# Thinning cross-engine semaphore waits in the hybrid attention/SSD encoder: reloads, chunk-score staging, output stores, PSUM bank reuse

A Trainium2 kernel in raw Bass, reviewed for correctness before it was run.

## The reference

~~~python
import math
import jax, jax.numpy as jnp
from jax import lax
import numpy as np
D_MODEL = 2048
BATCH = 1
SEQ = 512
DEPTH = 1
DEC_BATCH = 1
DEC_SEQ = 256
PAST_LEN = 128
ATTN_HEADS = 16
ATTN_HEAD_DIM = 128
ATTN_WIDTH = ATTN_HEADS * ATTN_HEAD_DIM
DILATED_PATTERNS = ((128, 1), (512, 4), (2048, 16))
N_BUCKETS = 32
BUCKET_MAX_DIST = 1024
SSM_HEADS = 32
SSM_HEAD_DIM = 64
SSM_WIDTH = SSM_HEADS * SSM_HEAD_DIM
SSM_GROUPS = 4
SSM_HEADS_PER_GROUP = SSM_HEADS // SSM_GROUPS
SSM_STATE = 128
CONV_WIDTH = 5
CHUNK = 128
CONV_CH = SSM_WIDTH + 2 * SSM_GROUPS * SSM_STATE
MIX_WIDTH = ATTN_WIDTH + SSM_WIDTH
IN_COLS = 4 * ATTN_WIDTH + SSM_WIDTH + CONV_CH + 2 * SSM_HEADS
EPS = 1e-6
kernel_name = "hybrid_dilated_attn_ssd_encoder"
def rmsnorm(x, g):
    xf = x.astype(jnp.float32)
    y = xf * lax.rsqrt(jnp.mean(xf * xf, axis=-1, keepdims=True) + EPS)
    return (y * g.astype(jnp.float32)).astype(x.dtype)
def t5_bucket(rel):
    nb = N_BUCKETS // 2
    max_exact = nb // 2
    ret = jnp.where(rel > 0, nb, 0)
    n = jnp.abs(rel)
    nf = jnp.maximum(n, 1).astype(jnp.float32)
    large = max_exact + (jnp.log(nf / max_exact) / math.log(BUCKET_MAX_DIST / max_exact)
                         * (nb - max_exact)).astype(jnp.int32)
    large = jnp.minimum(large, nb - 1)
    return ret + jnp.where(n < max_exact, n, large)
def banded_attention(q, k, v, bias, radius):
    bq, n, h, dh = q.shape
    nb = -(-n // radius)
    extra = nb * radius - n
    qb = jnp.pad(q, ((0, 0), (0, extra), (0, 0), (0, 0))).reshape(bq, nb, radius, h, dh)
    def neighbours(t):
        tb = jnp.pad(t, ((0, 0), (radius, extra + radius), (0, 0), (0, 0))).reshape(bq, nb + 2, radius, h, dh)
        return jnp.concatenate([tb[:, :-2], tb[:, 1:-1], tb[:, 2:]], axis=2)
    kb, vb = neighbours(k), neighbours(v)
    s = jnp.einsum("bnqhd,bnkhd->bnhqk", qb, kb, preferred_element_type=jnp.float32) * (1.0 / math.sqrt(dh))
    s = s + bias[None, None]
    qi = jnp.arange(radius)[:, None]
    kj = jnp.arange(3 * radius)[None, :]
    rel = kj - radius - qi
    key_pos = jnp.arange(nb)[:, None, None] * radius + kj[None] - radius
    valid = (jnp.abs(rel) <= radius)[None] & (key_pos >= 0) & (key_pos < n)
    s = jnp.where(valid[None, :, None], s, -jnp.inf)
    m = jnp.max(s, axis=-1, keepdims=True)
    p = jnp.exp(s - m)
    l = jnp.sum(p, axis=-1, keepdims=True)
    o = jnp.einsum("bnhqk,bnkhd->bnqhd", p, vb.astype(jnp.float32)) / jnp.swapaxes(l, 2, 3)
    lse = jnp.swapaxes(m + jnp.log(l), 2, 3)[..., 0]
    o = o.reshape(bq, nb * radius, h, dh)[:, :n]
    lse = lse.reshape(bq, nb * radius, h)[:, :n]
    return o, lse
def dilated_attention(q, k, v, rel_table):
    b, L, h, dh = q.shape
    outs, lses = [], []
    for window, dil in DILATED_PATTERNS:
        r = window // (2 * dil)
        n = L // dil
        def split(t):
            return t.reshape(b, n, dil, h, dh).transpose(0, 2, 1, 3, 4).reshape(b * dil, n, h, dh)
        rel = jnp.arange(3 * r)[None, :] - r - jnp.arange(r)[:, None]
        bias = rel_table[t5_bucket(rel * dil)].transpose(2, 0, 1).astype(jnp.float32)
        o, lse = banded_attention(split(q), split(k), split(v), bias, r)
        outs.append(o.reshape(b, dil, n, h, dh).transpose(0, 2, 1, 3, 4).reshape(b, L, h, dh))
        lses.append(lse.reshape(b, dil, n, h).transpose(0, 2, 1, 3).reshape(b, L, h))
    w = jax.nn.softmax(jnp.stack(lses, axis=0), axis=0)
    return jnp.einsum("pblh,pblhd->blhd", w, jnp.stack(outs, axis=0))
def ssd_scan(x, dt, a, bmat, cmat):
    b, L, g, hg, p = x.shape
    n = bmat.shape[-1]
    nc = L // CHUNK
    x = x.astype(jnp.float32)
    dt = dt.astype(jnp.float32)
    xc = (x * dt[..., None]).reshape(b, nc, CHUNK, g, hg, p)
    adt = (dt * a.astype(jnp.float32)).reshape(b, nc, CHUNK, g, hg)
    bc = bmat.astype(jnp.float32).reshape(b, nc, CHUNK, g, n)
    cc = cmat.astype(jnp.float32).reshape(b, nc, CHUNK, g, n)
    a_cs = jnp.cumsum(adt, axis=2)
    seg = a_cs[:, :, :, None] - a_cs[:, :, None, :]
    causal = jnp.tril(jnp.ones((CHUNK, CHUNK), dtype=bool))[None, None, :, :, None, None]
    decay = jnp.exp(jnp.where(causal, seg, -jnp.inf))
    cb = jnp.einsum("bclgn,bcsgn->bclsg", cc, bc)
    y_diag = jnp.einsum("bclsg,bclsgh,bcsghp->bclghp", cb, decay, xc)
    decay_states = jnp.exp(a_cs[:, :, -1:] - a_cs)
    states = jnp.einsum("bclgn,bclgh,bclghp->bcghpn", bc, decay_states, xc)
    chunk_decay = jnp.exp(a_cs[:, :, -1])
    def step(hstate, inp):
        s_c, d_c = inp
        return hstate * d_c[..., None, None] + s_c, hstate
    h0 = jnp.zeros((b, g, hg, p, n), jnp.float32)
    _, prev = lax.scan(step, h0, (jnp.moveaxis(states, 1, 0), jnp.moveaxis(chunk_decay, 1, 0)))
    prev = jnp.moveaxis(prev, 0, 1)
    y_off = jnp.einsum("bclgn,bcghpn,bclgh->bclghp", cc, prev, jnp.exp(a_cs))
    return (y_diag + y_off).reshape(b, L, g, hg, p)
def ssd_branch(z, xbc, dt_raw, conv_w, conv_b, dt_bias_f, dt_bias_b, a_log_f, a_log_b, d_skip, norm_g):
    b, L, _ = xbc.shape
    half = CONV_WIDTH // 2
    conv = lax.conv_general_dilated(xbc, conv_w[:, None, :], window_strides=(1,), padding=[(half, half)],
                                    dimension_numbers=("NWC", "WIO", "NWC"), feature_group_count=CONV_CH)
    xbc = jax.nn.silu(conv + conv_b)
    xs, bm, cm = jnp.split(xbc, [SSM_WIDTH, SSM_WIDTH + SSM_GROUPS * SSM_STATE], axis=-1)
    xs = xs.reshape(b, L, SSM_GROUPS, SSM_HEADS_PER_GROUP, SSM_HEAD_DIM)
    bm = bm.reshape(b, L, SSM_GROUPS, SSM_STATE)
    cm = cm.reshape(b, L, SSM_GROUPS, SSM_STATE)
    gh = (b, L, SSM_GROUPS, SSM_HEADS_PER_GROUP)
    dt_f = jax.nn.softplus((dt_raw[..., :SSM_HEADS] + dt_bias_f).astype(jnp.float32)).reshape(gh)
    dt_b = jax.nn.softplus((dt_raw[..., SSM_HEADS:] + dt_bias_b).astype(jnp.float32)).reshape(gh)
    a_f = -jnp.exp(a_log_f.astype(jnp.float32)).reshape(SSM_GROUPS, SSM_HEADS_PER_GROUP)
    a_b = -jnp.exp(a_log_b.astype(jnp.float32)).reshape(SSM_GROUPS, SSM_HEADS_PER_GROUP)
    y_f = ssd_scan(xs, dt_f, a_f, bm, cm)
    y_b = ssd_scan(xs[:, ::-1], dt_b[:, ::-1], a_b, bm[:, ::-1], cm[:, ::-1])[:, ::-1]
    y = y_f + y_b + d_skip.reshape(SSM_GROUPS, SSM_HEADS_PER_GROUP)[..., None] * xs
    y = y.reshape(b, L, SSM_WIDTH) * jax.nn.silu(z)
    y = rmsnorm(y.reshape(b, L, SSM_GROUPS, SSM_WIDTH // SSM_GROUPS), norm_g.reshape(SSM_GROUPS, -1))
    return y.reshape(b, L, SSM_WIDTH)
def hybrid_layer(x, pre_norm_g, w_in, rel_bias_table, attn_norm_g, conv_w, conv_b, dt_bias_fwd, dt_bias_bwd,
                 a_log_fwd, a_log_bwd, d_skip, ssm_norm_g, w_out, post_norm_g):
    b, L, _ = x.shape
    h = rmsnorm(x, pre_norm_g)
    proj = h @ w_in
    cuts = [ATTN_WIDTH, 2 * ATTN_WIDTH, 3 * ATTN_WIDTH, 4 * ATTN_WIDTH, 4 * ATTN_WIDTH + SSM_WIDTH,
            4 * ATTN_WIDTH + SSM_WIDTH + CONV_CH]
    q, k, v, z_attn, z_ssm, xbc, dt_raw = jnp.split(proj, cuts, axis=-1)
    hs = (b, L, ATTN_HEADS, ATTN_HEAD_DIM)
    o = dilated_attention(q.reshape(hs), k.reshape(hs), v.reshape(hs), rel_bias_table)
    attn_out = rmsnorm(o.reshape(b, L, ATTN_WIDTH), attn_norm_g) * jax.nn.silu(z_attn)
    ssm_out = ssd_branch(z_ssm, xbc, dt_raw, conv_w, conv_b, dt_bias_fwd, dt_bias_bwd, a_log_fwd, a_log_bwd,
                         d_skip, ssm_norm_g)
    mix = jnp.concatenate([attn_out.astype(x.dtype), ssm_out.astype(x.dtype)], axis=-1) @ w_out
    return (x + rmsnorm(mix, post_norm_g)).astype(x.dtype)
def setup_inputs(seed: int = 0) -> dict:
    key = jax.random.key(seed)
    ks = jax.random.split(key, 16)
    f32 = jnp.float32
    dt0 = jnp.exp(jax.random.uniform(ks[8], (DEPTH, SSM_HEADS), f32) * (math.log(0.1) - math.log(0.001))
                  + math.log(0.001))
    dt1 = jnp.exp(jax.random.uniform(ks[9], (DEPTH, SSM_HEADS), f32) * (math.log(0.1) - math.log(0.001))
                  + math.log(0.001))
    return {
        "x_prompt": jax.random.normal(ks[0], (BATCH, SEQ, D_MODEL), f32),
        "x_sample": jax.random.normal(ks[1], (DEC_BATCH, DEC_SEQ, D_MODEL), f32),
        "pre_norm_g": 1.0 + 0.1 * jax.random.normal(ks[2], (DEPTH, D_MODEL), f32),
        "w_in": jax.random.normal(ks[3], (DEPTH, D_MODEL, IN_COLS), f32) * D_MODEL ** -0.5,
        "rel_bias_table": 0.5 * jax.random.normal(ks[4], (N_BUCKETS, ATTN_HEADS), f32),
        "attn_norm_g": 1.0 + 0.1 * jax.random.normal(ks[5], (DEPTH, ATTN_WIDTH), f32),
        "conv_w": jax.random.normal(ks[6], (DEPTH, CONV_WIDTH, CONV_CH), f32) * CONV_WIDTH ** -0.5,
        "conv_b": 0.02 * jax.random.normal(ks[7], (DEPTH, CONV_CH), f32),
        "dt_bias_fwd": dt0 + jnp.log(-jnp.expm1(-dt0)),
        "dt_bias_bwd": dt1 + jnp.log(-jnp.expm1(-dt1)),
        "a_log_fwd": jnp.log(jax.random.uniform(ks[10], (DEPTH, SSM_HEADS), f32, 1.0, 16.0)),
        "a_log_bwd": jnp.log(jax.random.uniform(ks[11], (DEPTH, SSM_HEADS), f32, 1.0, 16.0)),
        "d_skip": 1.0 + 0.1 * jax.random.normal(ks[12], (DEPTH, SSM_HEADS), f32),
        "ssm_norm_g": 1.0 + 0.1 * jax.random.normal(ks[13], (DEPTH, SSM_WIDTH), f32),
        "w_out": jax.random.normal(ks[14], (DEPTH, MIX_WIDTH, D_MODEL), f32) * MIX_WIDTH ** -0.5,
        "post_norm_g": 1.0 + 0.1 * jax.random.normal(ks[15], (DEPTH, D_MODEL), f32),
    }
def reference(x_prompt, x_sample, pre_norm_g, w_in, rel_bias_table, attn_norm_g, conv_w, conv_b, dt_bias_fwd,
              dt_bias_bwd, a_log_fwd, a_log_bwd, d_skip, ssm_norm_g, w_out, post_norm_g):
    y_prompt = x_prompt
    y_sample = x_sample
    for i in range(DEPTH):
        y_prompt = hybrid_layer(y_prompt, pre_norm_g[i], w_in[i], rel_bias_table, attn_norm_g[i], conv_w[i],
                                conv_b[i], dt_bias_fwd[i], dt_bias_bwd[i], a_log_fwd[i], a_log_bwd[i], d_skip[i],
                                ssm_norm_g[i], w_out[i], post_norm_g[i])
        y_sample = hybrid_layer(y_sample, pre_norm_g[i], w_in[i], rel_bias_table, attn_norm_g[i], conv_w[i],
                                conv_b[i], dt_bias_fwd[i], dt_bias_bwd[i], a_log_fwd[i], a_log_bwd[i], d_skip[i],
                                ssm_norm_g[i], w_out[i], post_norm_g[i])
    return (y_prompt, y_sample)
_drawn_inputs = setup_inputs
def setup_inputs(seed=0):
    import zlib
    import numpy as np
    out = dict(_drawn_inputs(seed))
    spreads = {}
    factors = {'conv_b': 2.956}
    for name, (base, spread) in spreads.items():
        noise = np.random.default_rng([zlib.crc32(name.encode()), seed]).standard_normal(out[name].shape)
        drawn = base * np.exp(spread * noise) if base else spread * noise
        out[name] = __import__('jax').numpy.asarray(drawn.astype(out[name].dtype))
    for name, factor in factors.items():
        out[name] = (out[name] * factor).astype(out[name].dtype)
    return out
~~~

## The kernel before

This version passed the check below.

Parts that the change does not touch are left out, as marked.

~~~python
import math
from contextlib import ExitStack
import numpy as np
import concourse.bass as bass
from concourse import mybir
P = 128
D_MODEL = 2048
SEQ, DEC_SEQ = 512, 256
T = SEQ + DEC_SEQ
HEADS, HEAD_DIM = 16, 128
WINDOWS = ((128, 1), (512, 4), (2048, 16))
N_BUCKETS, BUCKET_MAX_DIST = 32, 1024
SSM_HEADS, SSM_GROUPS = 32, 4
CONV_W = 5
EPS = 1e-6
NEG = -1e30
KT = D_MODEL // P
TT = T // P
PCH = SEQ // P
HALF_T = T // 2
KC = 4
NCH = KT // KC
SSM_TILES = 16
COL_Q, COL_K, COL_V, COL_ZA, COL_ZS, COL_XS, COL_B, COL_C, COL_DT = (
    0, 2048, 4096, 6144, 8192, 10240, 12288, 12800, 13312)
LOOP_COLS = (COL_V, COL_Q, COL_K, COL_ZA, COL_XS, COL_ZS)
V, Q, K, ZA, XS, ZS = range(6)
TILES = len(LOOP_COLS)
PRO_TILES = 2 * SSM_GROUPS + 1
PRO_CHUNKS = PRO_TILES * NCH
IT_CHUNKS = TILES * NCH
STRIP = SEQ + 3 * P
BROW = 1024
RUNS = []
# ... lines 35 to 40 left out
PAIRS = sum(r[3] for r in RUNS)
GRP = 4
STEPS = 32 // GRP
STEP_GROUPS = (4, 5, 6, 7, 0, 1, 2, 3)
NB = 4
NBW = D_MODEL // NB
UNITS = STEPS * NB
DVE_PER_PASS = 28
# ... lines 49 to 65 left out
def encoder(nc, x_prompt, x_sample, pre_g, w_in, rel_table, attn_g, conv_w, conv_b, dtb_f, dtb_b,
# ... lines 67 to 69 left out
    ALU, ACT, AX = mybir.AluOpType, mybir.ActivationFunctionType, mybir.AxisListType
    ds = bass.ds
    ctx = ExitStack()
    with ctx:
        def sb(name, shape, dt=f32):
            return ctx.enter_context(nc.sbuf_tensor(name, shape, dt))
        def sem(name):
            return ctx.enter_context(nc.semaphore(name))
# ... lines 78 to 104 left out
        XW = T + 8
# ... lines 106 to 140 left out
        MG = GRP * T
        m_hi = [h_hi[:, i * MG:(i + 1) * MG] for i in range(2)]
        m_lo = [h_lo[:, i * MG:(i + 1) * MG] for i in range(2)]
        WG = GRP * NBW
# ... lines 145 to 155 left out
        ps = ctx.enter_context(nc.psum_tensor("ps", [P, 8, 512], f32))
# ... lines 157 to 169 left out
        bc_conved, bc_silu, pcb_ready, pcb_read, cb_stored = (sem(n) for n in (
            "bc_conved", "bc_silu", "pcb_ready", "pcb_read", "cb_stored"))
        dt_out, dtt_ready, dt_exp_arg, dt_exp, a_exp, adt_ready = (sem(n) for n in (
            "dt_out", "dtt_ready", "dt_exp_arg", "dt_exp", "a_exp", "adt_ready"))
# ... lines 174 to 177 left out
        scores_ready, sscores_ready, pt_ready, pts_ready, pv_ready, vt_ready = (sem(n) for n in (
            "scores_ready", "sscores_ready", "pt_ready", "pts_ready", "pv_ready", "vt_ready"))
        biased, negmax, probs_exp, normed, pt_out_act, pt_out_dve, pts_out = (sem(n) for n in (
            "biased", "negmax", "probs_exp", "normed", "pt_out_act", "pt_out_dve", "pts_out"))
        o_out, o_sq, att_gated, ua_stored, vt_out = (sem(n) for n in (
            "o_out", "o_sq", "att_gated", "ua_stored", "vt_out"))
        conved, xs_silu, xt_ready, xt_out, xsc_done, decay_arg, decay_exp, wmat_done = (sem(n) for n in (
            "conved", "xs_silu", "xt_ready", "xt_out", "xsc_done", "decay_arg", "decay_exp", "wmat_done"))
        off_ready, off_read, diag_ready, y_gated, ys_stored = (sem(n) for n in (
            "off_ready", "off_read", "diag_ready", "y_gated", "ys_stored"))
        dve_seq = sem("dve_seq")
        u_in, w2_in = sem("u_in"), [sem(f"w2_in{i}") for i in range(2)]
        g_in = sem("g_in")
        usq_done, m_hi_done, m_lo_done, w2_hi_done, w2_lo_done = (sem(n) for n in (
            "usq_done", "m_hi_done", "m_lo_done", "w2_hi_done", "w2_lo_done"))
        ssum_ready, stat_ready, stat_read, r_root, r_ready, part_ready, acc_added = (sem(n) for n in (
            "ssum_ready", "stat_ready", "stat_read", "r_root", "r_ready", "part_ready", "acc_added"))
        xb_in = [sem(f"xb_in{i}") for i in range(3)]
        fin_sq, fin_ms, fin_root, fin_done, y_out = (sem(n) for n in (
# ... lines 197 to 203 left out
        def _(sp):
# ... lines 205 to 216 left out
            def load_w(n, col, c, width=P, waited=False):
                src = w_rows[:, c * KC:(c + 1) * KC, ds(col, width)]
                if not waited and (not isinstance(n, int) or n >= NCH):
                    sp.wait_ge(w_lo_done, n - NCH + 1)
                sp.dma_start(w_raw[:, c, :].rearrange("p (k n) -> p k n", k=KC)[:, :, 0:width], src
# ... lines 222 to 228 left out
            sp.wait_ge(brow_out, 16)
            sp.dma_start(strip_scr, bass.AP(brow_scr.tensor, P - 1, [[BROW, HEADS], [-1, P], [1, STRIP]])
                         ).then_inc(strip_out, 16)
            sp.wait_ge(xt_done, KT)
# ... lines 233 to 237 left out
                             ).then_inc(row_in, 16)
            with sp.Fori(1, SSM_GROUPS) as g:
                gcol = sp.snap(g * P)
                for j, base in enumerate((COL_B, COL_C)):
                    for c in range(NCH):
                        load_w(2 * NCH * g + NCH * j + c, gcol + base, c)
            for c in range(NCH):
                load_w(2 * NCH * SSM_GROUPS + c, COL_DT, c, width=64)
            def reload(a):
                sp.wait_ge(diag_ready, 2 * a)
                sp.wait_ge(off_read, 2 * a)
                sp.wait_ge(wmat_done, a)
                sp.dma_start(decay.rearrange("p (d n) -> p d n", d=2),
                             loc_scr.rearrange("(d h) t -> d (h t)", d=2)[:, ds(a * 2 * T, 2 * T)]
                             .partition_broadcast(P)).then_inc(decay_in, 16)
                for h in range(2):
                    sp.dma_start(er[64 * h:64 * h + 64, :].rearrange("p (d n) -> p d n", d=2),
                                 er_scr.rearrange("(d h) t -> d (h t)", d=2)[:, ds(a * 2 * T + h * T, T)]
                                 .partition_broadcast(64)).then_inc(er_in, 16)
            def load_cb(a):
                sp.dma_start(cb, cb_scr[ds((a // 4) * P, P), :]).then_inc(cb_in, 16)
            def load_strip(i):
                sp.wait_ge(biased, 6 * i)
                sp.dma_start(strip, strip_scr[ds(i * P, P), :]).then_inc(strip_in, 16)
            def iteration(i, a):
                for m in range(IT_CHUNKS):
                    j, c = divmod(m, NCH)
                    if m == NCH and a is not None:
                        sp.wait_ge(w_lo_done, chunk_of(i, m) - NCH + 1)
                        load_cb(a)
                        load_w(chunk_of(i, m), i * P + LOOP_COLS[j], c, waited=True)
                    else:
                        load_w(chunk_of(i, m), i * P + LOOP_COLS[j], c)
                    if m == 3 and a is not None:
                        reload(a)
                    if m == 15:
                        load_strip(i)
            for m in range(16):
                j, c = divmod(m, NCH)
                load_w(chunk_of(0, m), LOOP_COLS[j], c)
            sp.wait_ge(strip_out, 16)
            load_strip(0)
            for m in range(16, IT_CHUNKS):
                j, c = divmod(m, NCH)
                load_w(chunk_of(0, m), LOOP_COLS[j], c)
            sp.wait_ge(rows_stored, 32)
            sp.wait_ge(cb_stored, 16 * SSM_GROUPS)
            with sp.Fori(0, HEADS - 1) as a:
                iteration(a + 1, a)
            reload(HEADS - 1)
            load_cb(HEADS - 1)
            sp.wait_ge(ua_stored, 16 * HEADS)
            sp.wait_ge(ys_stored, 16 * SSM_TILES)
            def load_u(s):
                if s:
                    sp.wait_ge(m_lo_done, GRP * s)
                    sp.wait_ge(ssum_ready, s)
                g0 = STEP_GROUPS[s] * GRP
                sp.dma_start(u_raw.rearrange("p (k t) -> p k t", k=GRP),
                             u_scr[g0 * P:(g0 + GRP) * P, :].rearrange("(k p) t -> p k t", p=P)).then_inc(u_in, 16)
# ... lines 298 to 324 left out
        def _(pe):
# ... lines 326 to 336 left out
            for k in range(KT):
# ... lines 338 to 342 left out
                last.then_inc(xt_done, 1)
            def gemm_half(n, tile, parity, half):
                if half == 0 and (not isinstance(tile, int) or tile >= 2):
                    pe.wait_ge(tile_out, tile - 1)
                for c in (2 * half, 2 * half + 1):
                    pe.wait_ge(w_lo_done, n + c + 1)
# ... lines 349 to 356 left out
                                    start=(k == 0 and p == 0), stop=(k == KT - 1 and p == 2))
                                if k == KT - 1 and p == 2 and b == 1:
                                    last.then_inc(tile_done, 1)
                                    last = None
                    if last is not None:
                        last.then_inc(w_used, 1)
            def cb_prompt(g):
                pe.wait_ge(bc_silu, 2 * g + 2)
                for sc in range(PCH):
                    if sc == 0:
                        pe.wait_ge(pcb_read, 5 * g)
                    nc.tensor.matmul(ps[:, 4 + sc, :], bcT[0][:, sc * P:(sc + 1) * P], bcT[1][:, 0:SEQ],
                                     start=True, stop=True).then_inc(pcb_ready, 1)
            def cb_sample(g):
                pe.wait_ge(pcb_read, 5 * g + 1)
                for q in range(2):
                    last = nc.tensor.matmul(ps[:, 4, q * DEC_SEQ:(q + 1) * DEC_SEQ],
                                            bcT[0][:, SEQ + q * P:SEQ + (q + 1) * P], bcT[1][:, SEQ:T],
                                            start=True, stop=True)
                last.then_inc(pcb_ready, 1)
            def bc_tiles(g, post):
                for half in range(4):
                    gemm_half(2 * NCH * g + NCH * (half // 2), 2 * g + half // 2, half // 2, half % 2)
                    if post is not None and half == 2:
                        cb_prompt(post)
                    if post is not None and half == 3:
                        cb_sample(post)
            pe.wait_ge(h_lo_done, KT)
            bc_tiles(0, None)
# ... lines 386 to 391 left out
            def dt_transposes():
                pe.wait_ge(dt_out, 1)
                pe.wait_ge(pcb_read, 5 * (SSM_GROUPS - 1) + 2)
                for c in range(TT):
                    last = nc.tensor.transpose(ps[:, 5, c * 64:(c + 1) * 64], dtT[:, c * P:(c + 1) * P],
                                               ident[0:64, 0:64])
                last.then_inc(dtt_ready, 1)
            def dt_cumulate():
                pe.wait_ge(adt_ready, 1)
                pe.wait_ge(pcb_read, 5 * SSM_GROUPS)
                adt3 = adt.rearrange("p (c n) -> p c n", c=TT)
                loc3 = ps[:, 4, 0:W6].rearrange("p (c n) -> p c n", c=TT)
# ... lines 404 to 415 left out
                for d, lc, sc0, n, pair0 in RUNS:
                    for q in range(n):
                        sc = sc0 + q
                        out = ps[:, 7, (pair0 + q) * 32:(pair0 + q + 1) * 32]
                        mids = range(sc + 1, lc) if d == 0 else range(lc + 1, sc)
                        last = nc.tensor.matmul(out, tri_strict[d], adt3[:, sc, 32 * d:32 * d + 32],
                                                start=True, stop=(len(mids) == 0))
                        for m in mids:
                            last = nc.tensor.matmul(out, ones, adt3[:, m, 32 * d:32 * d + 32],
                                                    start=False, stop=(m == mids[-1]))
                last.then_inc(cum_ready, 1)
            def slot(s, a, i):
                if a is not None and s == 0:
                    pe.wait_ge(tile_out, PRO_TILES + TILES * a + K + 1)
                    pe.wait_ge(vt_out, 2 * a + 2)
                    pe.wait_ge(y_gated, a)
                    for t in range(PCH):
                        nc.tensor.matmul(ps[:, 4 + t, :], qT[:, t * P:(t + 1) * P], kT[:, 0:SEQ],
                                         start=True, stop=True).then_inc(scores_ready, 1)
                if a is not None and s == 1:
                    pe.wait_ge(biased, 6 * a + 1)
                    for t in range(2):
                        last = nc.tensor.matmul(ps[:, 4, t * DEC_SEQ:(t + 1) * DEC_SEQ],
                                                qT[:, SEQ + t * P:SEQ + (t + 1) * P], kT[:, SEQ:T],
                                                start=True, stop=True)
                    last.then_inc(sscores_ready, 1)
                if a is not None and s == 2:
                    pe.wait_ge(normed, 6 * a + 4)
                    pe.wait_ge(biased, 6 * a + 6)
                    for b in range(PCH):
                        for t in range(PCH):
# ... lines 447 to 495 left out
                if a is not None and s == 9:
                    pe.wait_ge(off_read, 2 * a + 1)
                    pe.wait_ge(wmat_done, a + 1)
                    for c in range(TT):
                        b, o = (5, c) if c < PCH else (6, c - PCH)
                        for h in range(2):
                            last = nc.tensor.matmul(
                                ps[64 * h:64 * h + 64, b, o * P:(o + 1) * P],
                                x_tok[:, c * P + 64 * h:c * P + 64 * h + 64],
                                decay[:, h * T + c * P:h * T + (c + 1) * P], start=True, stop=True)
                        if c in (PCH - 1, TT - 1):
                            last.then_inc(diag_ready, 1)
                if i is not None and s == 10:
                    pe.wait_ge(tile_out, tile_of(i, V) + 1)
                    if a is not None:
                        pe.wait_ge(off_read, 2 * a + 2)
                    else:
                        pe.wait_ge(coef_exp, 1)
                        pe.wait_ge(loc_read, 1)
                    for half, bank in ((0, 7), (1, 4)):
                        for q in range(3):
                            c = 3 * half + q
# ... lines 518 to 529 left out
            iteration(0, None)
            with pe.Fori(0, HEADS - 1) as a:
                iteration(a + 1, a)
            for s in range(2 * TILES):
                slot(s, HEADS - 1, None)
            with pe.Fori(0, STEPS // 2) as pair:
                for par in range(2):
                    step = pair * 2 + par
                    pe.wait_ge(ssum_ready, step + 1)
                    pe.wait_ge(stat_read, step)
                    for t in range(TT):
                        last = nc.tensor.matmul(ps[:, 6, t:t + 1], ssum[:, t * P:(t + 1) * P], ones[:, 0:1],
                                                start=True, stop=True)
                    last.then_inc(stat_ready, 1)
                    pe.wait_ge(m_lo_done, GRP * step + GRP)
                    for nb in range(NB):
                        unit = pair * (2 * NB) + (par * NB + nb)
                        pe.wait_ge(w2_lo_done, unit + 1)
                        for t in range(TT):
# ... lines 549 to 557 left out
        def _(act):
# ... lines 559 to 565 left out
            for h in range(2):
                act.dma_start(skip_cols[64 * h:64 * h + 64, :],
                              d_skip[0].rearrange("(t h) -> h t", h=2)[h:h + 1, :].partition_broadcast(64)
                              .rearrange("p a b -> p (a b)"), allow_slow_non_contiguous=True).then_inc(small_in, 16)
            def split_hi(n, c, tile):
                act.wait_ge(w_in_s[c], 16 * tile + 16)
                if not isinstance(n, int) or n >= NCH:
                    if c == NCH - 1:
                        act.wait_ge(tile_done, tile)
                    else:
                        act.wait_ge(w_used, tile * (NCH - 1) + (c + 2 - NCH))
                nc.scalar.activation(w_hi[:, c, :], w_raw[:, c, :], ACT.Copy).then_inc(w_hi_done, 1)
            def tile_ready(tile):
                act.wait_ge(tile_done, tile + 1)
            def tile_into(tile, parity, dst, func=ACT.Copy, scale=1.0):
                nc.scalar.activation(dst.rearrange("p (b t) -> p b t", b=2),
                                     ps[:, 2 * parity:2 * parity + 2, 0:HALF_T], func, scale=scale
                                     ).then_inc(tile_out, 1)
            def tile_padded(parity, dst):
                nc.scalar.activation(dst[:, 2:2 + HALF_T], ps[:, 2 * parity, 0:HALF_T], ACT.Copy)
                nc.scalar.activation(dst[:, 2 + HALF_T:2 + SEQ], ps[:, 2 * parity + 1, 0:SEQ - HALF_T], ACT.Copy)
                nc.scalar.activation(dst[:, 6 + SEQ:6 + T], ps[:, 2 * parity + 1, SEQ - HALF_T:HALF_T], ACT.Copy
                                     ).then_inc(tile_out, 1)
            def silu(dst, src, done):
                nc.scalar.activation(dst[:, 0:SEQ], src[:, 0:SEQ], ACT.Silu)
# ... lines 591 to 599 left out
            def bc_steps(g, post):
                for s in range(4):
                    for m in (2 * s + 4, 2 * s + 5):
                        split_hi(2 * NCH * g + m, m % NCH, 2 * g + m // NCH)
                    if s == 1:
                        tile_ready(2 * g)
                        if post is not None:
                            act.wait_ge(bc_conved, 2 * post + 1)
                        else:
                            act.wait_ge(pads, 2)
                        tile_padded(0, bc_raw[0])
                        if post is not None:
                            act.wait_ge(pcb_ready, 5 * post)
                            silu(bcT[0], bc_conv[0], bc_silu)
                            act.wait_ge(bc_conved, 2 * post + 2)
                            silu(bcT[1], bc_conv[1], bc_silu)
                    if s == 3:
                        tile_ready(2 * g + 1)
                        tile_padded(1, bc_raw[1])
                        if post is not None:
                            store_cb(post)
            def store_cb(g):
                act.wait_ge(pcb_read, 5 * g + 5)
                act.dma_start(cb_scr[ds(g * P, P), :], cb).then_inc(cb_stored, 16)
            bc_steps(0, None)
            with act.Fori(0, SSM_GROUPS - 1) as g:
                bc_steps(g + 1, g)
            last = SSM_GROUPS - 1
            dt_n = 2 * NCH * SSM_GROUPS
            for s in range(2):
                for m in (2 * s + 4, 2 * s + 5):
                    split_hi(dt_n + m, m % NCH, PRO_TILES - 1 + m // NCH)
                if s == 1:
                    act.wait_ge(bc_conved, 2 * last + 1)
                    act.wait_ge(pcb_ready, 5 * last)
                    silu(bcT[0], bc_conv[0], bc_silu)
                    act.wait_ge(bc_conved, 2 * last + 2)
                    silu(bcT[1], bc_conv[1], bc_silu)
                    tile_ready(PRO_TILES - 1)
                    for b in range(2):
                        out = nc.scalar.activation(dtT[:, b * HALF_T:(b + 1) * HALF_T], ps[0:64, b, 0:HALF_T], ACT.Copy)
                        if b:
                            out.then_inc(dt_out, 1)
            act.wait_ge(dt_out, 1)
            nc.scalar.activation(cur[0:1, 120:121], cur[0:1, 114:115], ACT.Copy).then_inc(tile_out, 1)
            store_cb(last)
            def step(s, a, i):
# ... lines 647 to 671 left out
                        act.wait_ge(sscores_ready, a + 1)
                    tile_into(tile_of(i, Q), 0, qT, scale=HEAD_DIM ** -0.5)
                if a is not None and s == 3:
                    act.wait_ge(pts_ready, a + 1)
                    nc.scalar.activation(pT_s, ps[:, 4, :], ACT.Copy).then_inc(pts_out, 1)
                    act.wait_ge(conved, a + 1)
                    silu(xsT, conv, xs_silu)
                if a is not None and s == 4:
                    act.wait_ge(pv_ready, 2 * a + 1)
                    act.wait_ge(ua_stored, 16 * a)
                    nc.scalar.activation(oT[:, 0:SEQ], ps[:, 5, :], ACT.Copy).then_inc(o_out, 1)
                    act.wait_ge(pv_ready, 2 * a + 2)
                    nc.scalar.activation(oT[:, SEQ:T], ps[:, 6, 0:DEC_SEQ], ACT.Copy).then_inc(o_out, 1)
                    act.wait_ge(o_out, 2 * a + 2)
                    act.wait_ge(xs_silu, a + 1)
                    nc.scalar.activation(sqT[:, 0:T], oT, ACT.Square).then_inc(o_sq, 1)
                if i is not None and s == 5:
                    tile_ready(tile_of(i, K))
                    tile_into(tile_of(i, K), 1, kT)
                if a is not None and s == 5:
# ... lines 692 to 694 left out
                                             ACT.Copy).then_inc(xt_out, 1)
                    act.wait_ge(att_gated, a + 1)
                    act.dma_start(u_scr[ds(a * P, P), :], oT).then_inc(ua_stored, 16)
                if a is not None and s == 6:
                    act.wait_ge(decay_arg, a + 1)
                    nc.scalar.activation(decay, decay, ACT.Exp).then_inc(decay_exp, 1)
                if i is not None and s == 7:
                    tile_ready(tile_of(i, ZA))
                    tile_into(tile_of(i, ZA), 0, za, func=ACT.Silu)
                if i is not None and s == 9:
                    tile_ready(tile_of(i, XS))
                    if a is None:
                        act.wait_ge(pads, 3)
                    tile_padded(1, xs_raw)
                if i is not None and s == 10:
                    for half, bank in ((0, 7), (1, 4)):
                        act.wait_ge(vt_ready, 2 * i + half + 1)
                        nc.scalar.activation(v_tok[:, half * HALF_T:(half + 1) * HALF_T], ps[:, bank, 0:HALF_T],
                                             ACT.Copy).then_inc(vt_out, 1)
                if a is not None and s == 10:
                    act.wait_ge(y_gated, a + 1)
                    act.dma_start(u_scr[ds((a + HEADS) * P, P), :], y).then_inc(ys_stored, 16)
                if i is not None and s == 11:
                    tile_ready(tile_of(i, ZS))
# ... lines 719 to 736 left out
            def iteration(i, a, final=False):
                for s in range(2 * TILES):
# ... lines 739 to 741 left out
                    if a is None:
                        dt_step(s)
                    step(s, a, i)
            iteration(0, None)
            with act.Fori(0, HEADS - 2) as a:
                iteration(a + 1, a)
            iteration(HEADS - 1, HEADS - 2, final=True)
            for s in range(2 * TILES):
                step(s, HEADS - 1, None)
            def w2_split(u):
                act.wait_ge(w2_in[u % 2], 16 * (u // 2 + 1))
# ... lines 753 to 770 left out
            for s in range(STEPS):
                act.wait_ge(stat_read, s + 1)
                nc.scalar.activation(r_cur[:, s % 2, :], r_cur[:, s % 2, :], ACT.Sqrt).then_inc(r_root, 1)
                for nb in range(NB):
# ... lines 775 to 788 left out
        def _(dve):
# ... lines 790 to 831 left out
            def convolve(dst, src, tap, bias, done):
                W = T + 4
# ... lines 834 to 841 left out
                        ins.then_inc(done, 1)
            def bc_conv_step(g):
                taps = conv_cols[:, :].rearrange("p (k t) -> p k t", k=CONV_W)
                for q in range(2):
                    tile = 2 * g + q
                    ct = 16 + 4 * q + g
                    did(copy(tap_cur, taps[:, :, ds(ct, 1)].rearrange("p k t -> p (k t)")))
                    did(copy(bias_cur, convb_cols[:, ds(ct, 1)]))
                    settle()
                    dve.wait_ge(tile_out, tile + 1)
                    if not isinstance(g, int) or g > 0:
                        dve.wait_ge(bc_silu, 2 * g)
                    convolve(bc_conv[q], bc_raw[q], lambda k: tap_cur[:, k:k + 1], bias_cur, bc_conved)
                    dve.wait_ge(bc_conved, 2 * g + q + 1)
            def cb_out(g, sample):
                if not sample:
                    dve.wait_ge(cb_stored, 16 * g)
                own = cb[:, PAIRS * P:].rearrange("p (d c n) -> p d c n", d=2, c=TT)
                for bank in ((4,) if sample else (4, 5, 6, 7)):
                    dve.wait_ge(pcb_ready, 5 * g + (5 if sample else bank - 3))
                    srcs = (PCH, PCH + 1) if sample else (bank - 4,)
                    for sc in srcs:
                        base = (sc - PCH) * DEC_SEQ if sample else 0
                        first = PCH if sample else 0
                        for d in range(2):
                            o = base + (sc - first) * P
                            last = nc.vector.tensor_tensor(own[:, d, sc, :], ps[:, bank, o:o + P], tri_incl[d],
                                                           ALU.mult)
                        for d, lc, sc0, n, pair0 in RUNS:
                            if sc0 <= sc < sc0 + n:
                                pr, o = pair0 + sc - sc0, base + (lc - first) * P
                                last = copy(cb[:, pr * P:(pr + 1) * P], ps[:, bank, o:o + P])
                    last.then_inc(pcb_read, 1)
            def bc_steps(g, post):
                for s in range(4):
                    for m in (2 * s + 4, 2 * s + 5):
                        split_lo(2 * NCH * g + m, m % NCH)
                    if post is not None:
                        if s == 0:
                            bc_conv_step(post)
                        if s == 2:
                            cb_out(post, False)
                        if s == 3:
                            cb_out(post, True)
            bc_steps(0, None)
            BC_SEQ = 12
# ... lines 888 to 947 left out
            def step(s, a, i):
                if a is None:
                    return
                if s == 0:
                    taps = conv_cols[:, :].rearrange("p (k t) -> p k t", k=CONV_W)
                    did(copy(tap_cur, taps[:, :, ds(a, 1)].rearrange("p k t -> p (k t)")))
                    did(copy(bias_cur, convb_cols[:, ds(a, 1)]))
                    did(copy(skip_cur, skip_cols[:, ds(a, 1)]))
                    dve.wait_ge(scores_ready, PCH * a + PCH)
                    dve.wait_ge(strip_in, 16 * a + 16)
                    dve.wait_ge(ys_stored, 16 * a)
                    did(copy(coef_cur.rearrange("p (r h) -> p r h", h=2),
                             coef[:, :].rearrange("p (r h) -> p r h", h=32)[:, :, ds(a * 2, 2)]))
                    for dst, src in ((loc_cur, loc_cols), (dt_cur, dt_cols)):
                        for d in range(2):
                            did(copy(dst[:, 12 * d:12 * d + 12].rearrange("p (h c) -> p c h", h=2),
                                     src[:, :].rearrange("p (c n) -> p c n", c=TT)[:, :, ds(a * 2 + 32 * d, 2)]))
                    for t in range(PCH):
                        o = SEQ - P - t * P
                        nc.vector.tensor_tensor_reduce(
                            out=probs[:, t * SEQ:(t + 1) * SEQ], in0=ps[:, 4 + t, :], in1=strip[:, o:o + SEQ],
                            scale=1.0, scalar=-3e38, op0=ALU.add, op1=ALU.max,
                            accum_out=mx[:, t:t + 1]).then_inc(biased, 1)
                    dve.wait_ge(biased, 6 * a + 4)
                    nc.vector.tensor_scalar(nmx[:, 0:4], mx[:, 0:4], -1.0, None, ALU.mult).then_inc(negmax, 1)
                if s == 1:
# ... lines 974 to 976 left out
                    for t in range(2):
                        o = SEQ - P - t * P
                        nc.vector.tensor_tensor_reduce(
                            out=probs_s[:, t * DEC_SEQ:(t + 1) * DEC_SEQ],
                            in0=ps[:, 4, t * DEC_SEQ:(t + 1) * DEC_SEQ], in1=strip[:, o:o + DEC_SEQ],
                            scale=1.0, scalar=-3e38, op0=ALU.add, op1=ALU.max,
                            accum_out=mx[:, 4 + t:5 + t]).then_inc(biased, 1)
                    dve.wait_ge(biased, 6 * a + 6)
                    nc.vector.tensor_scalar(nmx[:, 4:6], mx[:, 4:6], -1.0, None, ALU.mult).then_inc(negmax, 1)
                    settle()
# ... lines 987 to 989 left out
                if s == 2:
# ... lines 991 to 997 left out
                    for b in (2, 3):
                        dve.wait_ge(pt_ready, 4 * a + b + 1)
                        copy(pT[:, b * SEQ:(b + 1) * SEQ], ps[:, 4 + b, :]).then_inc(pt_out_dve, 1)
                    dve.wait_ge(tile_out, PRO_TILES + TILES * a + XS + 1)
                    convolve(conv, xs_raw, lambda k: tap_cur[:, k:k + 1], bias_cur, conved)
                if s == 4:
# ... lines 1004 to 1023 left out
                if s == 6:
# ... lines 1025 to 1034 left out
                    nc.vector.tensor_tensor(decay[:, 0:2 * T], decay[:, 0:2 * T], decay[:, 2 * T:4 * T], ALU.add
                                            ).then_inc(wmat_done, 1)
                if s == 7:
                    dve.wait_ge(xs_silu, a + 1)
                    did(nc.vector.tensor_scalar(y, xsT, skip_cur, None, ALU.mult))
                    dve.wait_ge(er_in, 32 * a + 32)
                    for d, bp, bs, p0, p1, q0 in ((0, 5, 6, P, SEQ, P), (1, 7, 4, 0, SEQ - P, 0)):
                        dve.wait_ge(off_ready, 2 * a + d + 1)
                        tt(ytmp[:, p0:p1], ps[:, bp, p0:p1], er[:, d * T + p0:d * T + p1], ALU.mult)
                        nc.vector.tensor_tensor(ytmp[:, SEQ + q0:SEQ + q0 + P], ps[:, bs, q0:q0 + P],
                                                er[:, d * T + SEQ + q0:d * T + SEQ + q0 + P], ALU.mult
                                                ).then_inc(off_read, 1)
                        settle()
                        tt(y[:, p0:p1], y[:, p0:p1], ytmp[:, p0:p1], ALU.add)
                        dve.wait_ge(off_read, 2 * a + d + 1)
                        tt(y[:, SEQ + q0:SEQ + q0 + P], y[:, SEQ + q0:SEQ + q0 + P],
                           ytmp[:, SEQ + q0:SEQ + q0 + P], ALU.add)
                        settle()
                if s == 9:
                    dve.wait_ge(diag_ready, 2 * a + 1)
                    tt(y[:, 0:SEQ], y[:, 0:SEQ], ps[:, 5, :], ALU.add)
                    dve.wait_ge(diag_ready, 2 * a + 2)
                    tt(y[:, SEQ:T], y[:, SEQ:T], ps[:, 6, 0:DEC_SEQ], ALU.add)
                    settle()
                    dve.wait_ge(tile_out, PRO_TILES + TILES * a + ZS + 1)
                    nc.vector.tensor_tensor(y, y, zs, ALU.mult).then_inc(y_gated, 1)
            def iteration(i, a, final=False):
                for s in range(2 * TILES):
                    for m in (2 * s + 4, 2 * s + 5):
                        if not (final and m >= IT_CHUNKS):
                            split_lo(chunk_of(i, m), m % NCH)
                    if a is None:
                        dt_step(s)
                    step(s, a, i)
            iteration(0, None)
            start = seq[1]
            with dve.Fori(0, HEADS - 2) as a:
                seq[:] = [start + DVE_PER_PASS * a, 0]
                iteration(a + 1, a)
                assert seq[1] == DVE_PER_PASS, seq[1]
            seq[:] = [0, start + DVE_PER_PASS * (HEADS - 2)]
            iteration(HEADS - 1, HEADS - 2, final=True)
            for s in range(2 * TILES):
                step(s, HEADS - 1, None)
            dve.wait_ge(ua_stored, 16 * HEADS)
            dve.wait_ge(ys_stored, 16 * SSM_TILES)
            for t in range(TT):
                nc.vector.memset(acc[:, t * D_MODEL:(t + 1) * D_MODEL], 0.0).then_inc(acc_added, 1)
# ... lines 1083 to 1104 left out
            for s in range(STEPS):
                dve.wait_ge(stat_ready, s + 1)
                nc.vector.tensor_scalar(r_cur[:, s % 2, :], ps[:, 6, 0:TT],
                                        1.0 / (GRP * P if s < 4 else D_MODEL), EPS, ALU.mult, ALU.add
                                        ).then_inc(stat_read, 1)
                dve.wait_ge(r_root, s + 1)
                nc.vector.reciprocal(r_cur[:, s % 2, :], r_cur[:, s % 2, :]).then_inc(r_ready, 1)
# ... lines 1112 to 1137 left out
_INS = ["x_prompt", "x_sample", "pre_norm_g", "w_in", "rel_bias_table", "attn_norm_g", "conv_w", "conv_b",
        "dt_bias_fwd", "dt_bias_bwd", "a_log_fwd", "a_log_bwd", "d_skip", "ssm_norm_g", "w_out", "post_norm_g"]
_SCRATCH = [("u_scr", (2 * 16 * 128, 768)), ("brow_scr", (16, 1024)), ("strip_scr", (16 * 128, 896)),
            ("loc_scr", (64, 768)), ("er_scr", (64, 768)), ("cb_scr", (4 * 128, PAIRS * 128 + 2 * 768))]
def kernel(**inputs):
# ... lines 1143 to 1148 left out
    for name, a in [(n, inputs[n]) for n in _INS] + [("squares", squares), ("hots", hots)]:
        a = np.ascontiguousarray(a)
        arrays[f"in_{name}"] = a
        args.append(nc.dram_tensor(f"in_{name}", a.shape, f32, kind="ExternalInput").ap())
    for name, shape in _SCRATCH:
        args.append(nc.dram_tensor(name, shape, f32).ap())
    for name, shape in (("y_prompt", (1, SEQ, D_MODEL)), ("y_sample", (1, DEC_SEQ, D_MODEL))):
        args.append(nc.dram_tensor(name, shape, f32, kind="ExternalOutput").ap())
# ... lines 1157 to 1160 left out
~~~

## The change

The change removes waits that other waits already imply, and moves a few others to points where one wait covers several hazards. The decay, er and cb reloads become one group behind the weight-split count. Each output store is now awaited soon after it is issued rather than just before its buffer is rewritten. Results should be unchanged, with fewer semaphore instructions overall.

~~~diff
--- before.py
+++ after.py
@@ -243,34 +243,29 @@
                         load_w(2 * NCH * g + NCH * j + c, gcol + base, c)
             for c in range(NCH):
                 load_w(2 * NCH * SSM_GROUPS + c, COL_DT, c, width=64)
             def reload(a):
-                sp.wait_ge(diag_ready, 2 * a)
-                sp.wait_ge(off_read, 2 * a)
-                sp.wait_ge(wmat_done, a)
                 sp.dma_start(decay.rearrange("p (d n) -> p d n", d=2),
                              loc_scr.rearrange("(d h) t -> d (h t)", d=2)[:, ds(a * 2 * T, 2 * T)]
                              .partition_broadcast(P)).then_inc(decay_in, 16)
                 for h in range(2):
                     sp.dma_start(er[64 * h:64 * h + 64, :].rearrange("p (d n) -> p d n", d=2),
                                  er_scr.rearrange("(d h) t -> d (h t)", d=2)[:, ds(a * 2 * T + h * T, T)]
                                  .partition_broadcast(64)).then_inc(er_in, 16)
-            def load_cb(a):
                 sp.dma_start(cb, cb_scr[ds((a // 4) * P, P), :]).then_inc(cb_in, 16)
             def load_strip(i):
-                sp.wait_ge(biased, 6 * i)
+                if not isinstance(i, int):
+                    sp.wait_ge(biased, 6 * i)
                 sp.dma_start(strip, strip_scr[ds(i * P, P), :]).then_inc(strip_in, 16)
             def iteration(i, a):
                 for m in range(IT_CHUNKS):
                     j, c = divmod(m, NCH)
                     if m == NCH and a is not None:
                         sp.wait_ge(w_lo_done, chunk_of(i, m) - NCH + 1)
-                        load_cb(a)
+                        reload(a)
                         load_w(chunk_of(i, m), i * P + LOOP_COLS[j], c, waited=True)
                     else:
                         load_w(chunk_of(i, m), i * P + LOOP_COLS[j], c)
-                    if m == 3 and a is not None:
-                        reload(a)
                     if m == 15:
                         load_strip(i)
             for m in range(16):
                 j, c = divmod(m, NCH)
@@ -283,10 +278,10 @@
             sp.wait_ge(rows_stored, 32)
             sp.wait_ge(cb_stored, 16 * SSM_GROUPS)
             with sp.Fori(0, HEADS - 1) as a:
                 iteration(a + 1, a)
+            sp.wait_ge(y_gated, HEADS - 1)
             reload(HEADS - 1)
-            load_cb(HEADS - 1)
             sp.wait_ge(ua_stored, 16 * HEADS)
             sp.wait_ge(ys_stored, 16 * SSM_TILES)
             def load_u(s):
                 if s:
@@ -362,10 +357,8 @@
                         last.then_inc(w_used, 1)
             def cb_prompt(g):
                 pe.wait_ge(bc_silu, 2 * g + 2)
                 for sc in range(PCH):
-                    if sc == 0:
-                        pe.wait_ge(pcb_read, 5 * g)
                     nc.tensor.matmul(ps[:, 4 + sc, :], bcT[0][:, sc * P:(sc + 1) * P], bcT[1][:, 0:SEQ],
                                      start=True, stop=True).then_inc(pcb_ready, 1)
             def cb_sample(g):
                 pe.wait_ge(pcb_read, 5 * g + 1)
@@ -427,9 +420,8 @@
             def slot(s, a, i):
                 if a is not None and s == 0:
                     pe.wait_ge(tile_out, PRO_TILES + TILES * a + K + 1)
                     pe.wait_ge(vt_out, 2 * a + 2)
-                    pe.wait_ge(y_gated, a)
                     for t in range(PCH):
                         nc.tensor.matmul(ps[:, 4 + t, :], qT[:, t * P:(t + 1) * P], kT[:, 0:SEQ],
                                          start=True, stop=True).then_inc(scores_ready, 1)
                 if a is not None and s == 1:
@@ -504,8 +496,10 @@
                                 x_tok[:, c * P + 64 * h:c * P + 64 * h + 64],
                                 decay[:, h * T + c * P:h * T + (c + 1) * P], start=True, stop=True)
                         if c in (PCH - 1, TT - 1):
                             last.then_inc(diag_ready, 1)
+                if a is not None and s == 11:
+                    pe.wait_ge(y_gated, a + 1)
                 if i is not None and s == 10:
                     pe.wait_ge(tile_out, tile_of(i, V) + 1)
                     if a is not None:
                         pe.wait_ge(off_read, 2 * a + 2)
@@ -535,9 +529,8 @@
             with pe.Fori(0, STEPS // 2) as pair:
                 for par in range(2):
                     step = pair * 2 + par
                     pe.wait_ge(ssum_ready, step + 1)
-                    pe.wait_ge(stat_read, step)
                     for t in range(TT):
                         last = nc.tensor.matmul(ps[:, 6, t:t + 1], ssum[:, t * P:(t + 1) * P], ones[:, 0:1],
                                                 start=True, stop=True)
                     last.then_inc(stat_ready, 1)
@@ -608,9 +601,8 @@
                         else:
                             act.wait_ge(pads, 2)
                         tile_padded(0, bc_raw[0])
                         if post is not None:
-                            act.wait_ge(pcb_ready, 5 * post)
                             silu(bcT[0], bc_conv[0], bc_silu)
                             act.wait_ge(bc_conved, 2 * post + 2)
                             silu(bcT[1], bc_conv[1], bc_silu)
                     if s == 3:
@@ -620,8 +612,9 @@
                             store_cb(post)
             def store_cb(g):
                 act.wait_ge(pcb_read, 5 * g + 5)
                 act.dma_start(cb_scr[ds(g * P, P), :], cb).then_inc(cb_stored, 16)
+                act.wait_ge(cb_stored, 16 * g + 16)
             bc_steps(0, None)
             with act.Fori(0, SSM_GROUPS - 1) as g:
                 bc_steps(g + 1, g)
             last = SSM_GROUPS - 1
@@ -630,9 +623,8 @@
                 for m in (2 * s + 4, 2 * s + 5):
                     split_hi(dt_n + m, m % NCH, PRO_TILES - 1 + m // NCH)
                 if s == 1:
                     act.wait_ge(bc_conved, 2 * last + 1)
-                    act.wait_ge(pcb_ready, 5 * last)
                     silu(bcT[0], bc_conv[0], bc_silu)
                     act.wait_ge(bc_conved, 2 * last + 2)
                     silu(bcT[1], bc_conv[1], bc_silu)
                     tile_ready(PRO_TILES - 1)
@@ -677,9 +669,8 @@
                     act.wait_ge(conved, a + 1)
                     silu(xsT, conv, xs_silu)
                 if a is not None and s == 4:
                     act.wait_ge(pv_ready, 2 * a + 1)
-                    act.wait_ge(ua_stored, 16 * a)
                     nc.scalar.activation(oT[:, 0:SEQ], ps[:, 5, :], ACT.Copy).then_inc(o_out, 1)
                     act.wait_ge(pv_ready, 2 * a + 2)
                     nc.scalar.activation(oT[:, SEQ:T], ps[:, 6, 0:DEC_SEQ], ACT.Copy).then_inc(o_out, 1)
                     act.wait_ge(o_out, 2 * a + 2)
@@ -700,8 +691,10 @@
                     nc.scalar.activation(decay, decay, ACT.Exp).then_inc(decay_exp, 1)
                 if i is not None and s == 7:
                     tile_ready(tile_of(i, ZA))
                     tile_into(tile_of(i, ZA), 0, za, func=ACT.Silu)
+                if a is not None and s == 8:
+                    act.wait_ge(ua_stored, 16 * a + 16)
                 if i is not None and s == 9:
                     tile_ready(tile_of(i, XS))
                     if a is None:
                         act.wait_ge(pads, 3)
@@ -847,16 +840,12 @@
                     ct = 16 + 4 * q + g
                     did(copy(tap_cur, taps[:, :, ds(ct, 1)].rearrange("p k t -> p (k t)")))
                     did(copy(bias_cur, convb_cols[:, ds(ct, 1)]))
                     settle()
-                    dve.wait_ge(tile_out, tile + 1)
-                    if not isinstance(g, int) or g > 0:
-                        dve.wait_ge(bc_silu, 2 * g)
+                    dve.wait_ge(tile_out, 2 * g + 2)
                     convolve(bc_conv[q], bc_raw[q], lambda k: tap_cur[:, k:k + 1], bias_cur, bc_conved)
                     dve.wait_ge(bc_conved, 2 * g + q + 1)
             def cb_out(g, sample):
-                if not sample:
-                    dve.wait_ge(cb_stored, 16 * g)
                 own = cb[:, PAIRS * P:].rearrange("p (d c n) -> p d c n", d=2, c=TT)
                 for bank in ((4,) if sample else (4, 5, 6, 7)):
                     dve.wait_ge(pcb_ready, 5 * g + (5 if sample else bank - 3))
                     srcs = (PCH, PCH + 1) if sample else (bank - 4,)
@@ -954,9 +943,8 @@
                     did(copy(bias_cur, convb_cols[:, ds(a, 1)]))
                     did(copy(skip_cur, skip_cols[:, ds(a, 1)]))
                     dve.wait_ge(scores_ready, PCH * a + PCH)
                     dve.wait_ge(strip_in, 16 * a + 16)
-                    dve.wait_ge(ys_stored, 16 * a)
                     did(copy(coef_cur.rearrange("p (r h) -> p r h", h=2),
                              coef[:, :].rearrange("p (r h) -> p r h", h=32)[:, :, ds(a * 2, 2)]))
                     for dst, src in ((loc_cur, loc_cols), (dt_cur, dt_cols)):
                         for d in range(2):
@@ -1057,8 +1045,10 @@
                     tt(y[:, SEQ:T], y[:, SEQ:T], ps[:, 6, 0:DEC_SEQ], ALU.add)
                     settle()
                     dve.wait_ge(tile_out, PRO_TILES + TILES * a + ZS + 1)
                     nc.vector.tensor_tensor(y, y, zs, ALU.mult).then_inc(y_gated, 1)
+                if s == 11:
+                    dve.wait_ge(ys_stored, 16 * a + 16)
             def iteration(i, a, final=False):
                 for s in range(2 * TILES):
                     for m in (2 * s + 4, 2 * s + 5):
                         if not (final and m >= IT_CHUNKS):
~~~

## The check

The check is the build for the chip, then a run in the instruction-level simulator with its race detector on. The run must end, and the outputs must be finite and agree with the reference within bounds. The ways it can end:

A. it passes
B. a data race: two accesses to the same memory (SBUF, PSUM or DRAM) that nothing orders, a PSUM bank conflict among them
C. a semaphore race: a wait that different increments can meet, or an increment or clear that is not ordered with a wait and can change what the wait sees
D. deadlock or hang: instructions wait on each other for ever, whether the build finds the cycle, the simulator stops, or the run times out
E. NaN or inf turns up in an output or on the way
F. wrong values: finite, but they differ from the reference by more than the check allows
G. a read of memory that was never written or still holds another tile's data, or an access out of bounds
H. the build refuses the kernel: no space, an operand or instruction that the hardware rules do not allow, or a check of the builder such as low-precision accumulation
I. the chip stops the program with an error

## The review, before the run

Each removed wait needs another chain of waits that implies it.

**Reload of `decay`, `er`, `cb`.** `reload(a)` now follows only `sp.wait_ge(w_lo_done, chunk_of(i, m) - NCH + 1)` with i = a+1 and m = 4. That means the split of chunk (a+1, 0) is complete.
- The vector engine splits m = 2s+4 and 2s+5, so this chunk is m = 24 of iteration a, at s = 10.
- `step(9, a-1)` precedes it and has waited for `diag_ready` 2a. The PE reads of `decay` are therefore over, and PE had itself waited for `wmat_done` a.
- The `er` reads at s = 7 are followed by `settle()` and a wait on `off_read`.
- Before the last head, `y_gated` ≥ 15 carries the same facts for head 14.
- For a = 0, `rows_stored` 32 and `cb_stored` 64 still stand in front.
- `load_w` needed the same `w_lo_done` wait, so there is no new cycle.

**Strip.** Only the wait for zero at i = 0 disappears. Inside the loop i is symbolic, so `biased` 6i remains.

**Prologue, banks 4–7 and `bcT`.** `cb_prompt(g)` no longer waits for `pcb_read` 5g.
- ACT waits for that value in `store_cb(g-1)`, before the silu of g. PE waits for `bc_silu` 2g+2.
- The same `store_cb` wait covers the dropped `pcb_ready` 5·post. DVE raises `pcb_read` 5·post only after `pcb_ready` 5·post.
- The last group also works, since `store_cb(2)` runs inside the loop before the silu of group 3.

**`cb` against its store.** ACT waits for `cb_stored` 16g+16 directly after the DMA. The chain to the next overwrite is ACT silu, PE matmul, `pcb_ready` 5g+1, then `cb_out(g)`. The full count of 16 is awaited, as the Trainium skill page "DMA: Bandwidth & Descriptors" requires.

**`bc_conv`.** DVE now waits for `tile_out` 2g+2 for both q.
- That increment comes from `tile_padded(1, bc_raw[1])` at s = 3, after both silus of g-1 at s = 1. A wait for 2g+1 would by itself prove less, because `tile_padded(0)` precedes the silus.
- No deadlock: ACT raises 2g+2 in `bc_steps(g)`, before it asks for `bc_conved` 2g+1 in the next pass.

**PE `y_gated`.** Waiting for a+1 at slot 11 precedes slot 0 of the next head, so banks 5 and 6 are free for scores. DVE step 9 needs PE slot 9 and the ZS tile of iteration a, which is already out. It needs nothing after slot 11.

**`oT` and `y`.**
- `oT` is stored at s = 5, awaited at s = 8 and rewritten at the next s = 4.
- `y`, part of `probs`, is stored by ACT at s = 10, awaited by DVE at s = 11 and its bytes are rewritten from the next s = 0.
- DVE at s = 11 needs ACT to reach step 10. That needs PE slot 10, whose chunks 20 and 21 were split at s = 8 and whose `off_read` came at s = 7. The loop closes without a cycle.
- In the `final` pass the m ≥ 24 splits are skipped, and the same reasoning holds.

**Least trusted: the dropped `stat_read` wait, bank 6.** Part of this code is not shown.
- `ssum` has one buffer, so DVE cannot rebuild it for step s+1 until it has waited for `stat_ready` s+1. The bank-6 read comes immediately after that wait, so `ssum_ready` s+2 should follow it.
- Independently, each unit appears to fill six 512-column banks, so PE must wait for earlier accumulations. Those use r of this step and follow `stat_read`.
- A conflict would need the next `ssum_ready` to be raised ahead of the read.

**Semaphores.** Each affected store semaphore has one DMA in flight per wait, and engine semaphores keep a single incrementing engine. The new waits add no counted vector instruction, so `DVE_PER_PASS` = 28 still holds. Arithmetic, shapes and layouts are unchanged.

A 88%, B 5%, C 2%, D 3%, E 0.5%, F 0.5%, G 0.5%, H 0.4%, I 0.1%.

Forecast: A

## The result

The version passed the check.

## Which parts matter

Each of these was run through the same check:

- the change without its part at lines 247 to 267 (from `sp.wait_ge(diag_ready, 2 * a)`) of the kernel before: deadlocked ("DeadlockException: Deadlock detected! / simulate(): machine quiescent with 42 timeline(s) still parked — deadlock: /   core 0 I-2443: parked on DeviceAcquire { device: Engine { engine: PE, component: WAIT_STAGE }, role: OTHER, parts: DeviceParts { mask: 65535, mode: 0 } }")
- the change without its part at lines 431 to 539 (from `pe.wait_ge(y_gated, a)`) of the kernel before: passed the check
- the change without its part at lines 681 to 853 (from `act.wait_ge(ua_stored, 16 * a)`) of the kernel before: passed the check

## Why

The version passed with the race detector on, so the shorter set of waits is sufficient in the simulator. The chains below come from tracing the printed code. The slips named here were not run.

**Reload of `decay`, `er` and `cb`.** In `iteration(i, a)` with i = a + 1, the only guard left is `sp.wait_ge(w_lo_done, chunk_of(i, m) - NCH + 1)` at m = 4.
- It needs chunk m = 0 of iteration a + 1 to be split. DVE splits that chunk as m = 2s + 4 = 24, at s = 10 of iteration a.
- Each trip of the DVE loop over s splits first and then calls `step(s, a, i)`. The split at s = 10 therefore follows step 9 of head a - 1, which has already waited for `diag_ready` 2a.
- PE raises `diag_ready` after reading `decay`, and before those reads it waits for `wmat_done`. The `er` reads of step 7 are closed by `settle()` and the `off_read` waits.

The move from m = 3 to m = 4 matters to this chain. The `load_w` at m = 3 proves only that chunk 23 of iteration a is split. DVE does that at s = 9, before step 9. By this chain alone, a reload there without its old waits would not be ordered against PE's `decay` reads. Whether PE's order of slots and matmul halves gives another chain is not shown in the printed code.

**The last reload.** `sp.wait_ge(y_gated, HEADS - 1)` stands in front of it. The last `load_w` in the SP loop (i = 15, m = 23) proves only chunk 19, which is split at s = 7, before step 7 of head 14. Without the `y_gated` wait, the reads of `er` and `decay` for head 14 could still be ahead.

**The run that deadlocked.** With lines 247 to 267 put back, `load_cb(a)` stands at m = 4 again. The call `if m == 3 and a is not None:` with `reload(a)`, and the later `load_cb(HEADS - 1)`, lie outside that range and stay deleted.
- In code order, the only remaining `reload` on SP comes after its loop. DVE waits at the latest at `dve.wait_ge(er_in, 32 * a + 32)`, in step 7 of head 0, during iteration 1.
- DVE has then split up to m = 2·7 + 5 = 19. SP can load up to m = 23 of iteration 1. For the next chunk it needs m = 20, which DVE splits only after that step.
- SP cannot leave its loop, so no `reload` is issued and both wait.

By this reading the run shows that the pieces of the move belong together. It does not show that the removed waits were harmful. The tool message names a parked PE instruction, not this pair.

**`bc_conv` in the prologue.** `dve.wait_ge(tile_out, 2 * g + 2)` is met by `tile_padded(1, bc_raw[1])` at s = 3. On ACT this comes after both silus of group g - 1 at s = 1. A wait for 2g + 1 would be met by `tile_padded(0, bc_raw[0])`, which precedes those silus.

**`bcT` and banks 4 to 7.** ACT passes `pcb_read` 5g in `store_cb(g - 1)` before the silus of group g, and PE waits for those silus.

**`cb`.** `act.wait_ge(cb_stored, 16 * g + 16)` now directly follows the store. In the prologue DVE's next write to `cb` comes behind ACT's next silu and PE's `pcb_ready`.

**PE and stores.** The `y_gated` wait at slot 11 precedes slot 0 of the next head. The run with lines 431 to 539 restored passed, and so did the run with lines 681 to 853 restored. The first range holds PE's `y_gated` and `stat_read` waits, the second ACT's `ua_stored` waits and the `bc_conv` waits. Old and new versions of those both pass.

**Not settled.** Bank 6 without `pe.wait_ge(stat_read, step)` passed. Which chain orders the next statistics matmul after DVE's read cannot be followed in full through the printed code. The prologue waits on `pcb_read`, `pcb_ready` and `cb_stored`, and the moved `ys_stored` wait, were not isolated by any run.

## On a chip

The pass shows that the accesses are ordered in the simulator; nothing shown is a run on a chip. If the bank-6 ordering in the output phase did not hold there, the Trainium skill page "PSUM — Partial Sum Buffer" says a TensorE write that meets a VectorE read in one bank and quadrant raises an error, and that such a read mostly returns wrong data.

## The review in hindsight

The forecast was right. The step that decided it was "this chunk is m = 24 of iteration a, at s = 10", followed by "`step(9, a-1)` precedes it and has waited for `diag_ready` 2a". That turned a wait about weight splits into proof that PE had finished with `decay`.

The least-trusted place, the dropped `stat_read` wait, caused no failure. The run with that part restored also passed, so the runs do not single out the argument given for it. The review rested on `ssum` having one buffer and on a unit that "appears to fill six 512-column banks", and it marked that as partly unseen.

It did not note that one chunk earlier, at m = 3, its chain would not have covered the reload.

## What to carry to other kernels

When a wait is dropped because another one implies it, find the instruction that raises the counter and check its place in the producer's program order against the last access to the buffer. One loop step earlier can prove much less. When a transfer moves between helper functions, move all of its calls together: here, restoring only part of the move deadlocked. A part that passes when restored shows only that the old waits were compatible, not that they were needed.
